# A change to a kernel

A Trainium2 kernel in raw Bass. Each change is traced through the code before it is run; then its result is given, and at the end why.

## The inputs

From the reference program:

~~~python
D_MODEL = 2048
BATCH = 1
SEQ = 256
DEPTH = 1
CHUNK = 64
Q_BLOCK = 128
D_PLE = 256
EPS = 1e-6
POOL_WIDTH = D_MODEL // 2
POOL_WINDOWS = (2, 4, 8, 16)
POOL_GROUPS = len(POOL_WINDOWS)
POOL_GROUP_WIDTH = POOL_WIDTH // POOL_GROUPS
V_HEAD = 128
MLA_HEADS = (D_MODEL // 2) // V_HEAD
MLA_WIDTH = MLA_HEADS * V_HEAD
QK_NOPE = 128
QK_ROPE = 64
QK_HEAD = QK_NOPE + QK_ROPE
Q_LORA = 512
KV_LORA = 512
ROPE_THETA = 10000.0
MIX_WIDTH = POOL_WIDTH + MLA_WIDTH
IN_COLS = POOL_WIDTH + Q_LORA + KV_LORA + QK_ROPE
PEER_HEADS = 8
PEER_NKEYS = 128
PEER_EXPERTS = PEER_NKEYS * PEER_NKEYS
PEER_DKEY = 256
PEER_HALF = PEER_DKEY // 2
PEER_TOPK = 16
PEER_TOK_BLOCK = 128
N_ATT_HEADS = 8
HEAD_DIM = 128
ATT_WIDTH = N_ATT_HEADS * HEAD_DIM
MOBA_BLOCK = 256
MOBA_TOPK = 3
Q_CHUNK = 128
N_SGU_GROUPS = 8
SGU_GROUP_DIM = 128
SGU_WIDTH = N_SGU_GROUPS * SGU_GROUP_DIM
SGU_CHUNK = 128
IN_WIDTH = 4 * ATT_WIDTH + 3 * SGU_WIDTH + 2 * D_MODEL
NEG_INF = -1e30
def setup_inputs(seed=0):
    out = dict(first_inputs(seed))
    for name, value in second_inputs(seed + 1).items():
        if name != "x":
            out[name + "_2"] = value
    return out
def setup_inputs(seed=0):
    import zlib
    import numpy as np
    out = dict(_drawn_inputs(seed))
    spreads = {}
    factors = {'mix_norm_gain': 3.028,
     'q_lat_gain': 8.0,
     'kv_lat_gain': 6.671,
     'q_norm_gain': 8.0,
     'k_norm_gain': 7.377,
     'ple_norm_gain': 193.078,
     'norm_g_2': 8.0,
     'q_norm_g_2': 34.932,
     'k_norm_g_2': 90.876,
     'sgu_norm_g_2': 24.292,
     'b_spatial_2': 9.861,
     'ffn_norm_gain': 4.114}
    for name, (base, spread) in spreads.items():
        noise = np.random.default_rng([zlib.crc32(name.encode()), seed]).standard_normal(out[name].shape)
        drawn = base * np.exp(spread * noise) if base else spread * noise
        out[name] = __import__('jax').numpy.asarray(drawn.astype(out[name].dtype))
    for name, factor in factors.items():
        out[name] = (out[name] * factor).astype(out[name].dtype)
    return out
~~~

## The kernel

This version passes the check below. Parts that the changes do not touch are left out, as marked.

~~~python
from contextlib import ExitStack
import numpy as np
import concourse.bass as bass
from concourse import mybir
F32, F32R = mybir.dt.float32, mybir.dt.float32r
I32, U32 = mybir.dt.int32, mybir.dt.uint32
ALU, ACT = mybir.AluOpType, mybir.ActivationFunctionType
AX = mybir.AxisListType.X
S = 256
NT = 2
D = 2048
DK = 16
EPS = 1e-6
POOL_W, POOL_WINDOWS = 1024, (2, 4, 8, 16)
NH, QN, QR, LORA = 8, 128, 64, 512
# ... lines 16 to 19 left out
CW = 2048
NC = 512
RAW = 4
SPL = 2
GR = 8
UNITS = 16
LAG = 1
DIAGS = 8
TAIL = UNITS - LAG
# ... lines 29 to 43 stand in the diff
SLOT_OF = [slot_of_row(n) for n in range(len(ROW_ORDER))]
ROW_ROUND = [SLOT_OF[:n + 1].count(SLOT_OF[n]) for n in range(len(ROW_ORDER))]
# ... lines 46 to 48 left out
RSTD = 0
KEYS = 41
C_IN, C_ROPE, C_POOL, C_UQ, C_UKV, C_OUT, C_KEYS, C_PQ, C_PROJ, C_GATE, C_IN2, C_MERGE, C_OUT2, CHUNKS = (
# ... lines 52 to 63 stand in the diff
for _n, _w in (("mix", 16), ("ffn", 16), ("ple", 16), ("norm2", 16), ("pool_scale", 8), ("q_lat", 4), ("kv_lat", 4),
# ... lines 65 to 75 left out
SIGNALS = (
# ... lines 77 to 79 left out
    "pool_mm", "pool_hi", "pool_lo", "ypool_mm", "ypool_hi", "ypool_lo",
# ... lines 81 to 87 stand in the diff
    "pv2_mm", "pv2_out", "att_T", "att_hi", "att_lo", "ws_ok",
# ... lines 89 to 92 left out
def build(nc, x, cols, rows, positions, ffn_gain, pool_op, p_t, w_spatial_t, weights, expert_u, expert_v, out):
    with ExitStack() as ctx:
        def sb(name, shape, dt=F32):
            return ctx.enter_context(nc.sbuf_tensor(name, shape, dt))
        def placed():
            return -(-nc.sbuf_base // 32) * 32
        def over(name, base, at, shape, dt=F32R):
# ... lines 100 to 108 stand in the diff
        h = sb("h", [128, NT, D])
        W_at = placed()
        W = sb("W", [128, 20736])
        colv = sb("colv", [128, N_COLS])
        rowv = sb("rowv", [128, N_ROWS])
        ident = sb("ident", [128, 128])
        mask = sb("mask", [128, 2, 256])
        tmp = sb("tmp", [128, 1024])
        pos = sb("pos", [128, NT], I32)
        trig = sb("trig", [128, 2, NT, 32])
        st = sb("st", [128, 96])
        idx = sb("idx", [128, NT, 128], I32)
        gate = sb("gate", [128, NT, 128])
        act = sb("act", [128, NT, 128])
        ps = ctx.enter_context(nc.psum_tensor("ps", [128, 8, 512], F32))
# ... lines 124 to 139 left out
        def two(ap, g):
            return ap[:, 2 * g:2 * g + 2, :].rearrange("p k s -> p (k s)")
        xh = xT[:, 0, :].rearrange("p (k s) -> p k s", k=DK)
        xl = xT[:, 1, :].rearrange("p (k s) -> p k s", k=DK)
# ... lines 144 to 154 left out
        KH, KL = over("KH", W_at, 16384, [CW]), over("KL", W_at, 18432, [CW])
        ropeT = W[0:QR, 20480:20480 + S]
        xn = w(0, NT, D)
        ffn_row = W[:, 14336:14336 + D]
        qb = w(4096, NT, NC)
        qh, ql = over("qh", W_at, 6144, [4, S]), over("ql", W_at, 7168, [4, S])
        s0 = [W[:, 5120:5120 + NC], W[:, 5632:5632 + NC]]
        s1 = W[:, 12288:12288 + D]
        pTs = w(6144, 2, S)
# ... lines 164 to 170 stand in the diff
        sg = tmp[:, :].rearrange("p (t n) -> p t n", t=NT)
# ... lines 172 to 178 left out
        sTh, sTl = over("sTh", W_at, 0, [8, S]), over("sTl", W_at, 7 * AW, [8, S])
        def part2(t, s, n=1):
# ... lines 181 to 187 stand in the diff
            return sem[f"evac{b % 2}"], b // 2 + 1
# ... lines 189 to 205 left out
        two_heads = Topk(2, 0)
        one_head = Topk(1, 256)
        s_now = tmp[:, 0:256]
        def rows_used(eng, n):
            kind, unit, j = ROW_ORDER[n]
            if kind == "u":
                eng.wait_ge(sem["u_used"], 16 * unit + j + 1)
            else:
# ... lines 214 to 219 stand in the diff
            def load_x(part):
                cs = slice(part * NC, (part + 1) * NC)
                for t in range(NT):
                    sp.dma_start(h[:, t, cs], x[t * 128:(t + 1) * 128, cs]).then_inc(sem[f"load_x{part}"], 16)
            load_x(0)
            load_x(1)
            for c in range(CHUNKS):
# ... lines 227 to 229 left out
                if RAW_BEFORE[c] is not None:
# ... lines 231 to 237 stand in the diff
            g.wait_ge(sem["consts"], 1)
            g.affine_select(out=ident[:, :], in_=tmp[:, 0:128], compare_op=ALU.is_equal, fill=0.0, base=0,
# ... lines 240 to 244 left out
                            pattern=[[-1, 128]], channel_multiplier=1).then_inc(sem["consts"], 1)
# ... lines 246 to 262 stand in the diff
            g.affine_select(out=heads(wsT, 8), in_=heads(wsT, 8), compare_op=ALU.is_ge, fill=0.0, base=0,
                            pattern=[[0, 8], [1, 128]], channel_multiplier=-1).then_inc(sem["ws_ok"], 1)
        def tensor_program(pe):
            def matmul3(o, a, b, start, stop):
                pe.matmul(o, a[0], b[0], start=start, stop=False)
                pe.matmul(o, a[0], b[1], start=False, stop=False)
                return pe.matmul(o, a[1], b[0], start=False, stop=stop)
            def block_step(b, c, qn, n_q, q0=0, cols_n=NC, lhs=None, bank=None):
# ... lines 271 to 277 stand in the diff
                    cs = slice(k * cols_n, (k + 1) * cols_n)
                    return pe.matmul(ps[:, (banks_of(b) if bank is None else bank) + t, 0:cols_n], x[:, q0 + qn * 4 + k, s], w_[:, cs], start=start, stop=stop)
                pe.wait_ge(sem["hi_done"], c + 1)
# ... lines 281 to 284 left out
                m.then_inc(sem["hi_used"], 1)
                pe.wait_ge(sem["lo_done"], c + 1)
# ... lines 287 to 289 left out
                m.then_inc(sem["used"], 1)
# ... lines 291 to 300 left out
            def entry(e, part, src=h_of):
                for g in (2 * part, 2 * part + 1):
                    if g >= 4:
                        pe.wait_ge(sem["turned_lo"], 8 * e + g - 3)
                    turn(4 + g % 4, src, g, sem["turned"])
            def entry_ready(e, part):
                pe.wait_ge(sem["turned_lo"], 8 * e + 2 * part + 2)
# ... lines 308 to 352 left out
                    pe.wait_ge(sem["squared"], 2)
# ... lines 354 to 368 left out
            pe.wait_ge(sem["hi_done"], C_ROPE + 1)
# ... lines 370 to 373 left out
            m.then_inc(sem["hi_used"], 1)
            pe.wait_ge(sem["lo_done"], C_ROPE + 1)
            for k in range(DK):
                m = pe.matmul(rope_at, rlo[:, k * QR:(k + 1) * QR], xh[:, k, :], start=False, stop=(k == DK - 1))
            m.then_inc(sem["used"], 1)
# ... lines 379 to 381 left out
            pe.wait_ge(sem["lo_done"], C_POOL + 1)
# ... lines 383 to 389 left out
            pe.transpose(ps[:, 4, 0:128], ident[:, :], ident[:, :]).then_inc(sem["used"], 1)
# ... lines 391 to 455 left out
            for n in range(4):
                block_step(B_OUT + n, C_OUT + 8 + 2 * n, 0, 2, q0=8)
                if n:
                    pe.wait_ge(evac_of(B_OUT + n - 1)[0], evac_of(B_OUT + n - 1)[1])
                    entry(E_FFN, n - 1)
                block_step(B_OUT + n, C_OUT + 9 + 2 * n, 1, 2, q0=8)
# ... lines 462 to 484 stand in the diff
                            m = pe.transpose(ps[:, 2 + g, (2 * k + t) * 128:(2 * k + t + 1) * 128],
                                             qb[:, t, (2 * g + k) * 128:(2 * g + k + 1) * 128], ident[:, :])
                    m.then_inc(sem["query_T"], 1)
            def query_scores(n):
                pe.wait_ge(sem["query_lo"], 2 * n + 2)
                for t in range(NT):
                    for k in range(4):
                        s = slice(t * 128, (t + 1) * 128)
                        c = slice((4 * n + k) * 128, (4 * n + k + 1) * 128)
                        m = matmul3(ps[:, 2 + t, k * 128:(k + 1) * 128], (qh[:, k, s], ql[:, k, s]), (KH[:, c], KL[:, c]), start=True, stop=True)
                    m.then_inc(sem["query_mm"], 1)
# ... lines 496 to 502 stand in the diff
                for n in range(2):
                    b = B_PROJ + 2 * c + n
                    pe.wait_ge(evac_of(b - 2)[0], evac_of(b - 2)[1])
                    for t in range(NT):
                        for k in range(2):
                            cs = slice((n * 2 + k) * NC, (n * 2 + k + 1) * NC)
# ... lines 509 to 520 stand in the diff
                if unit == NH:
                    pe.wait_ge(evac_of(B_PROJ + 2)[0], evac_of(B_PROJ + 2)[1])
                    pe.wait_ge(evac_of(B_PROJ + 3)[0], evac_of(B_PROJ + 3)[1])
                for j in range(16):
# ... lines 525 to 527 left out
                    for b in banks:
                        last = UNITS - 1 if b < 2 else TAIL - 1
# ... lines 530 to 542 stand in the diff
            pe.wait_ge(sem["peer_in"], 8)
            entry(E_PLE, 1)
            for n in range(4):
                for qn in range(4):
# ... lines 547 to 551 left out
                    if n == 3 and qn in (1, 2, 3):
                        if qn == 1:
                            pe.wait_ge(sem["squared"], 6)
# ... lines 555 to 678 left out
        def scalar_program(a):
# ... lines 680 to 685 left out
                        a.wait_ge(sem["used"], SPLIT_BEFORE[c] + 1)
                    else:
                        a.wait_ge(sem["hi_used"], HI_USED[SPLIT_BEFORE[c]])
                        a.wait_ge(sem["lo_done"], SPLIT_BEFORE[c] + 1)
                a.activation(split_into(c)[0], raw[:, RAW_OF[c], :], ACT.Copy).then_inc(sem["hi_done"], 1)
            def entry(e, part, used):
                a.wait_ge(sem["used"], used)
# ... lines 693 to 702 left out
            def square_rows(e, t):
                if t == 0:
                    a.wait_ge(sem["turned_lo"], 8 * e + 8)
                if t:
                    a.wait_ge(sem["squared"], 2 * e + 1)
                a.activation(junk, h[:, t, :], ACT.Square, accum_out=st[:, RSTD + t:RSTD + t + 1]).then_inc(sem["squared"], 1)
            def root(n_mean, ap, mean, done):
                a.wait_ge(sem[mean], n_mean)
                a.activation(ap, ap, ACT.Sqrt).then_inc(sem[done], 1)
# ... lines 712 to 746 left out
            a.wait_ge(sem["used"], C_ROPE + 1)
# ... lines 748 to 800 left out
            a.wait_ge(sem["used"], C_OUT)
            for (dst, g, gain), n in zip(puts, (2, 4, 6, 8, 10, 12)):
                a.wait_ge(sem["head_T"], n)
                s = 1.0 if gain is None else colv[:, gain:gain + 1]
                a.activation(dst[:, g * 512:(g + 1) * 512], ps[:, 4 + g % 4, :], ACT.Copy, scale=s).then_inc(sem["head_put_a"], 1)
# ... lines 806 to 816 left out
            for k in range(0, NH, 2):
                a.wait_ge(sem["prob_T"], k + 1)
                a.activation(pT[:, k, :], ps[:, 4 + k % 4, 0:384], ACT.Copy).then_inc(sem["prob_put_a"], 1)
                if k == 2:
                    split(33)
            a.wait_ge(sem["used"], C_UKV + 4)
# ... lines 823 to 863 stand in the diff
                ap = gate[:, 0, 32 * k:32 * k + 32] if k < 4 else gate[:, 1, :]
                a.wait_ge(sem["gate_in"], k + 1)
                a.activation(ap, ap, ACT.Exp).then_inc(sem["gate_exp"], 1)
# ... lines 867 to 870 left out
            def proj_out(c):
                for n in range(2):
                    b = B_PROJ + 2 * c + n
                    a.wait_ge(*((sem["proj_mm"], c + 1) if n == 0 else (sem["used"], C_PROJ + c + 1)))
# ... lines 875 to 921 stand in the diff
                a.wait_ge(sem["used"], last + 1)
# ... lines 923 to 926 left out
                m.then_inc(evac_of(b)[0], 1)
            for n in range(4):
                for qn in range(4):
# ... lines 930 to 938 left out
                    if n == 0 and qn == 3:
                        root(3, st[:, RSTD:RSTD + NT], "mean_ok", "root_ok")
                        a.wait_ge(sem["rstd_ok"], 3)
# ... lines 942 to 998 left out
                    a.wait_ge(sem["rstd_ok"], 4)
# ... lines 1000 to 1043 left out
        def vector_program(v):
            steps = [0]
            def own(ins):
                ins.then_inc(sem["v_step"], 1)
                steps[0] += 1
                return steps[0]
            def settled(n=None):
                v.wait_ge(sem["v_step"], n or steps[0])
            def split(c):
                hi, lo = split_into(c)
                v.wait_ge(sem["hi_done"], c + 1)
                if c >= SPL and c != C_KEYS:
                    v.wait_ge(sem["used"], SPLIT_BEFORE[c] + 1)
                v.tensor_tensor(lo, raw[:, RAW_OF[c], :], hi.bitcast(F32), ALU.subtract).then_inc(sem["lo_done"], 1)
# ... lines 1058 to 1069 left out
            def row_rstd(e):
                ss = st[:, RSTD:RSTD + NT]
                v.wait_ge(sem["squared"], 2 * e + 2)
                v.tensor_scalar(ss, ss, 1.0 / D, EPS, ALU.mult, ALU.add).then_inc(sem["mean_ok"], 1)
                v.wait_ge(sem["root_ok"], e + 1)
                v.reciprocal(ss, ss).then_inc(sem["rstd_ok"], 1)
                v.wait_ge(sem["rstd_ok"], e + 1)
            def scaled_out(b, c, dst, scale, cols_n=NC):
                v.wait_ge(sem["used"], c + 1)
# ... lines 1079 to 1082 left out
                v.wait_ge(sem["used"], c + 1)
# ... lines 1084 to 1295 left out
            for g in range(NH // 2):
                v.wait_ge(sem["pv_hi"], g + 1)
                v.tensor_tensor(two(xl[:, 8:16, :], g), ps[:, 6 + g % 2, :], two(xh[:, 8:16, :], g).bitcast(F32),
                                ALU.subtract).then_inc(sem["pv_lo"], 1)
            for n in range(4):
                split(34 + 2 * n)
                if n:
                    entry(E_FFN, n - 1)
# ... lines 1304 to 1326 stand in the diff
                        lambda s_, o, i: v.max_index(i[:, 0:8], o[:, 0:8], s_),
# ... lines 1328 to 1335 left out
            def best_keys(tk, scores, best, best_f, between):
                top16([(scores[:, k, j, :], best[:, k, j, :], tk.best_u[:, k, j, :]) for k in range(tk.nh) for j in range(2)], between)
                settled()
                own(v.tensor_copy(best_f, tk.best_u))
# ... lines 1340 to 1369 left out
            def gates_in(t, cs):
                n = (cs.stop - cs.start) // 16
                g3 = heads(gate[:, t, cs], n)
                settled()
                own(v.tensor_copy(st[:, 72:72 + n].unsqueeze(2), g3[:, :, 0:1]))
                settled()
                v.tensor_tensor(g3, g3, per_head(st[:, 72:72 + n], n, 16), ALU.subtract).then_inc(sem["gate_in"], 1)
# ... lines 1377 to 1386 left out
            def unit_weights(unit):
                t, cs = unit // NH, slice(16 * (unit % NH), 16 * (unit % NH) + 16)
                v.wait_ge(sem["act_ok"], unit + 1)
                v.tensor_tensor(act[:, t, cs], act[:, t, cs], gate[:, t, cs], ALU.mult).then_inc(sem["w_ok"], 1)
            def dot(unit, j):
                t, n, c = unit // NH, ROW_AT["u", unit, j], 16 * (unit % NH) + j
                row_landed(v, n)
                slot = slots[SLOT_OF[n]]
                v.tensor_tensor_reduce(slot, slot, xn[:, t, :], 1.0, 0.0, ALU.mult, ALU.add, act[:, t, c:c + 1]).then_inc(sem["u_used"], 1)
            def peer_in(t, bank, b):
                cs = slice(b * NC, (b + 1) * NC)
# ... lines 1398 to 1439 stand in the diff
                best_keys(one_head, s1[:, n * 256:(n + 1) * 256].rearrange("p (h a b) -> p h a b", h=1, a=2),
                          best1v[:, n:n + 1], best1_fv[:, n:n + 1], nothing)
# ... lines 1442 to 1465 stand in the diff
                    if p == 7 and j == 6:
# ... lines 1467 to 1471 left out
            v.wait_ge(sem["v_used"], 16 * TAIL)
# ... lines 1473 to 1580 left out
                    v.wait_ge(sem["used"], c + 1)
# ... lines 1582 to 1586 left out
                    v.wait_ge(sem["used"], c + 1)
# ... lines 1588 to 1641 left out
def blocks_of(wt):
    K, N = wt.shape
    return wt.reshape(K // 512, 4, 128, N // NC, NC).transpose(3, 0, 2, 1, 4).reshape(-1, 128, CW)
def kernel(**inputs):
# ... lines 1646 to 1651 left out
    rope = np.zeros((128, CW), f32)
# ... lines 1653 to 1665 stand in the diff
    cols = np.concatenate([col(a["mix_norm_gain"]), col(a["ffn_norm_gain"]), col(a["ple_norm_gain"]), col(a["norm_g_2"]), col(a["pool_scale"]),
# ... lines 1667 to 1672 left out
    for g, win in enumerate(POOL_WINDOWS):
        for t in range(S):
            lo = max(0, t - win + 1)
# ... lines 1676 to 1690 left out
~~~

## The check

Each version is built for the chip and then run in the instruction-level simulator with its race detector on. The run must end, and the outputs must be finite and agree with the reference within bounds. A version can fail by a data race, a semaphore race, a deadlock, NaN or inf, wrong values, a read of memory that it has not written, or a refusal by the build. The simulator fills memory that was never written with NaN and refuses most reads of bytes that still belong to an earlier tile.

## Change 1, to the kernel above

~~~diff
--- before.py
+++ after.py
@@ -29,15 +29,17 @@
 ROW_ORDER = ([("u", unit, j) for unit in range(LAG) for j in range(16)]
              + [(kind, unit, j) for p in range(UNITS) for j in range(16) for kind, unit in (("u", p + LAG), ("v", p)) if unit < UNITS])
 ROW_AT = {what: n for n, what in enumerate(ROW_ORDER)}
-FEW_ROWS = 48
+FEW_ROWS = ROW_AT["u", 4, 0]
 LAST_ROWS = 16
-SCHEDULE = (["d", "", "", "d", "", "", "", "d", "", "d", "", "", ""],
-            ["rw", "r", "rd", "r", "rd", "r", "rd", "rr", "rd", "rr", "r", "rr", "r"],
-            ["rw", "r", "r", "ro", "r", "rs", "r", "rr", "r", "rr", "r", "rr", "r"],
-            ["rw", "r", "r", "ro", "r", "r", "r", "rr", "r", "rr", "r", "rr", "r"])
+SCHEDULE = {
+    "head": ["r", "r", "", "r", "", "r", "", "r", "", "r", "", "r", "r"],
+    1: ["r", "", "r", "", "r", "", "r", "r", "", "r", "r", "r", ""],
+    2: ["r", "rd", "r", "r", "rd", "r", "r", "rd", "r", "r", "rd", "r", "rr"],
+    3: ["r", "r", "r", "r", "r", "r", "r", "r", "r", "r", "r", "r", ""],
+}
 def slot_of_row(n):
     if n < FEW_ROWS:
-        return n % 4
+        return (0, 1, 2, 3, 8, 9)[n % 6]
     if n >= len(ROW_ORDER) - LAST_ROWS:
         return (0, 1, 4, 5, 6, 7)[n % 6]
     return n % GR
@@ -52,12 +54,14 @@
     0, 16, 17, 18, 21, 25, 41, 42, 58, 60, 76, 132, 180, 196)
 B_IN, B_ROPE, B_UQ, B_UKV, B_POOL, B_OUT, B_PQ, B_PROJ, B_GATE, B_IN2, B_MERGE, B_OUT2 = (
     0, 4, 5, 8, 12, 16, 20, 24, 28, 32, 46, 62)
-TWO_RAW = range(C_PQ + 6, C_GATE + 2)
+TWO_RAW = range(C_PQ + 4, C_GATE + 2)
+ONE_SPLIT = range(C_PQ + 4, C_PROJ)
 RAW_OF = [c % 2 if c in TWO_RAW else c % RAW for c in range(CHUNKS)]
 RAW_ROUND = [RAW_OF[:c + 1].count(RAW_OF[c]) for c in range(CHUNKS)]
 RAW_BEFORE = [max((b for b in range(c) if RAW_OF[b] == RAW_OF[c]), default=None) for c in range(CHUNKS)]
 OTHER_CHUNKS = (C_POOL, C_KEYS, C_PROJ, C_PROJ + 1)
-SPLIT_BEFORE = [c - 2 * SPL if c - SPL == C_KEYS else c - SPL for c in range(CHUNKS)]
+BUF_OF = [0 if c in ONE_SPLIT else c % SPL for c in range(CHUNKS)]
+SPLIT_BEFORE = [max((b for b in range(c) if BUF_OF[b] == BUF_OF[c] and b != C_KEYS), default=None) for c in range(CHUNKS)]
 HI_USED = [sum(b not in OTHER_CHUNKS for b in range(c + 1)) for c in range(CHUNKS)]
 E_MIX, E_FFN, E_PLE, E_NORM2, E_MERGED = range(5)
 COLS, _at = {}, 0
@@ -81,7 +85,7 @@
     "head_sq", "head_mean", "head_root", "heads_ok", "head_T", "head_put_v", "head_put_a",
     "score_mm", "score_masked", "score_max", "score_exp", "prob_ok", "prob_T", "prob_put_v", "prob_put_a",
     "pv_mm", "pv_hi", "pv_lo",
-    "proj_mm", "query_T", "query_hi", "query_lo", "query_mm", "query_out", "pT_hi", "pT_lo", "chosen",
+    "proj_mm", "ffn_sq", "half_out", "query_T", "query_hi", "query_lo", "query_mm", "query_out", "pT_hi", "pT_lo", "chosen",
     "idx1_ok", "u_used", "v_used", "tail_used", "gate_in", "gate_exp", "act_ok", "w_ok", "diag_ok", "peer_in", "emb_ok",
     "grp_sq", "grp_mean", "grp_root", "grp_ok", "silu_a", "head2_T", "head2_put_v", "head2_put_a",
     "score2_mm", "score2_masked", "score2_max", "score2_exp", "prob2_ok", "prob2_T", "prob2_put_v", "prob2_put_a",
@@ -100,9 +104,11 @@
             return nc.alloc_sbuf_tensor_at(name, [128] + shape, dt, offset=base + 4 * at)
         sem = {n: ctx.enter_context(nc.semaphore(n)) for n in SIGNALS}
         landed = [ctx.enter_context(nc.semaphore(f"landed{r}")) for r in range(RAW)]
-        row_in = [ctx.enter_context(nc.semaphore(f"row_in{r}")) for r in range(GR)]
+        row_in = [ctx.enter_context(nc.semaphore(f"row_in{r}")) for r in range(GR + 2)]
         raw = sb("raw", [128, RAW, CW])
+        whi_at = placed()
         whi = sb("whi", [128, SPL, CW], F32R)
+        wlo_at = placed()
         wlo = sb("wlo", [128, SPL, CW], F32R)
         xT_at = placed()
         xT = sb("xT", [128, 2, DK * S], F32R)
@@ -164,7 +170,8 @@
         pTh, pTl = over("pTh", W_at, 6656, [2, S]), over("pTl", W_at, 7168, [2, S])
         proj = w(16384, NT, D)
         xT_rows = over("xT_rows", xT_at, 0, [4, D], F32)
-        slots = [W[:, 8192:8192 + D], W[:, 10240:10240 + D], raw[:, 2, :], raw[:, 3, :]] + [xT_rows[:, r, :] for r in range(4)]
+        slots = [W[:, 8192:8192 + D], W[:, 10240:10240 + D], raw[:, 2, :], raw[:, 3, :]] + [xT_rows[:, r, :] for r in range(4)] + [
+            over("whi_row", whi_at, CW, [D], F32)[:, :], over("wlo_row", wlo_at, CW, [D], F32)[:, :]]
         diag = w(14336, DIAGS, 128)
         best1, best1_f = W[:, 15360:15616], W[:, 15616:15872]
         junk = ps[:, 4:8, :].rearrange("p a b -> p (a b)")
@@ -181,7 +188,7 @@
             return B[:, t, s * AW:(s + n) * AW]
         o2 = [part2(0, 0), part2(1, 0)]
         def split_into(c):
-            return (KH[:, :], KL[:, :]) if c == C_KEYS else (whi[:, c % SPL, :], wlo[:, c % SPL, :])
+            return (KH[:, :], KL[:, :]) if c == C_KEYS else (whi[:, BUF_OF[c], :], wlo[:, BUF_OF[c], :])
         def banks_of(b):
             return 2 * (b % 2)
         def evac_of(b):
@@ -214,6 +221,8 @@
                 eng.wait_ge(sem["v_used"], 16 * unit + j + 1)
                 if unit >= TAIL:
                     eng.wait_ge(sem["tail_used"], 16 * (unit - TAIL) + j + 1)
+        def slot_left(eng, slot):
+            rows_used(eng, max(n for n in range(len(ROW_ORDER)) if SLOT_OF[n] == slot))
         def row_landed(eng, n):
             eng.wait_ge(row_in[SLOT_OF[n]], 16 * ROW_ROUND[n])
         def sync_program(sp):
@@ -231,7 +240,7 @@
                     sp.wait_ge(sem["lo_done"], RAW_BEFORE[c] + 1)
                 if c == TWO_RAW.stop:
                     for slot in (2, 3):
-                        rows_used(sp, max(n for n in range(len(ROW_ORDER)) if SLOT_OF[n] == slot))
+                        slot_left(sp, slot)
                 sp.dma_start(raw[:, RAW_OF[c], :], weights[c]).then_inc(landed[RAW_OF[c]], 16)
         def gpsimd_program(g):
             g.memset(tmp[:, 0:128], 1.0).then_inc(sem["consts"], 1)
@@ -246,17 +255,19 @@
             def gather(dst, table, t, c, signal):
                 g.indirect_dma_start(dst, None, table[:, :],
                                      bass.IndirectOffsetOnAxis(idx[:, t, c:c + 1], 0)).then_inc(signal, 16)
-            g.wait_ge(sem["lo_done"], TWO_RAW.start)
+            g.wait_ge(sem["lo_done"], C_PQ + 2)
             for n, (kind, unit, j) in enumerate(ROW_ORDER):
                 if ROW_BEFORE[n] is not None:
                     rows_used(g, ROW_BEFORE[n])
+                if n == 4:
+                    g.wait_ge(sem["used"], C_PQ + 4)
                 if n == FEW_ROWS:
                     g.wait_ge(sem["used"], C_PROJ)
                 if kind == "u" and j == 0:
                     if unit >= NH:
                         g.wait_ge(sem["idx1_ok"], unit - NH + 1)
-                    elif unit % 2 == 0:
-                        g.wait_ge(sem["chosen"], unit // 2 + 1)
+                    elif unit < 2 or unit % 2 == 0:
+                        g.wait_ge(sem["chosen"], (1, 2, 3, 3, 4, 4, 5, 5)[unit])
                 t, c = unit // NH, 16 * (unit % NH) + j
                 gather(slots[SLOT_OF[n]], expert_u if kind == "u" else expert_v, t, c, row_in[SLOT_OF[n]])
             g.wait_ge(sem["load_ws"], 16)
@@ -271,7 +282,7 @@
                 lh, ll = lhs or (xh, xl)
                 if qn == 0 and b >= 2:
                     pe.wait_ge(evac_of(b - 2)[0], evac_of(b - 2)[1])
-                hi, lo = whi[:, c % SPL, :], wlo[:, c % SPL, :]
+                hi, lo = whi[:, BUF_OF[c], :], wlo[:, BUF_OF[c], :]
                 nk = 4 if cols_n == NC else DK
                 def product(k, t, x, w_, start, stop):
                     s = slice(t * 128, (t + 1) * 128)
@@ -462,23 +473,51 @@
             pe.wait_ge(sem["lo_done"], C_KEYS + 1)
             pe.wait_ge(sem["turned_lo"], 8 * E_FFN + 5)
             pe.transpose(ps[:, 4, 0:128], ident[:, :], ident[:, :]).then_inc(sem["used"], 1)
+            def half_step(g, i, between):
+                c = C_PQ + 2 * g + i
+                hi, lo = whi[:, BUF_OF[c], :], wlo[:, BUF_OF[c], :]
+                def product(k, t, x, w_, start, stop):
+                    return pe.matmul(ps[:, t, g * 256:(g + 1) * 256], x[:, 8 * i + k, t * 128:(t + 1) * 128], w_[:, k * 256:(k + 1) * 256],
+                                     start=start, stop=stop)
+                pe.wait_ge(sem["hi_done"], c + 1)
+                for k in range(8):
+                    if k in between:
+                        between[k]()
+                    for t in range(NT):
+                        product(k, t, xh, hi, i == 0 and k == 0, False)
+                        m = product(k, t, xl, hi, False, False)
+                m.then_inc(sem["hi_used"], 1)
+                pe.wait_ge(sem["lo_done"], c + 1)
+                for k in range(8):
+                    for t in range(NT):
+                        m = product(k, t, xh, lo, False, i == 1 and k == 7)
+                m.then_inc(sem["used"], 1)
+            def last_entry():
+                pe.wait_ge(evac_of(B_OUT + 3)[0], evac_of(B_OUT + 3)[1])
+                entry(E_FFN, 3)
+            def head_turn(g):
+                if g == 0:
+                    pe.wait_ge(sem["half_out"], 1)
+                else:
+                    pe.wait_ge(evac_of(B_PQ)[0], evac_of(B_PQ)[1])
+                    pe.wait_ge(sem["query_out"], 2)
+                for k in range(2):
+                    for t in range(NT):
+                        m = pe.transpose(ps[:, 2 + g, (2 * k + t) * 128:(2 * k + t + 1) * 128],
+                                         qb[:, t, (2 * g + k) * 128:(2 * g + k + 1) * 128], ident[:, :])
+                m.then_inc(sem["query_T"], 1)
+            def head_scores(g):
+                pe.wait_ge(sem["query_lo"], g + 1)
+                for t in range(NT):
+                    for k in (2 * g, 2 * g + 1):
+                        s, c = slice(t * 128, (t + 1) * 128), slice(k * 128, (k + 1) * 128)
+                        m = matmul3(ps[:, 2 + t, c], (qh[:, k, s], ql[:, k, s]), (KH[:, c], KL[:, c]), start=True, stop=True)
+                    m.then_inc(sem["query_mm"], 1)
             def query_step(i):
-                if i == 0:
-                    entry_ready(E_FFN, 0)
-                if i < 3:
-                    entry_ready(E_FFN, i)
-                if i == 3:
-                    entry_ready(E_FFN, 3)
                 block_step(B_PQ + i // 4, C_PQ + i, i % 4, 4, bank=0)
-                if i == 1:
-                    pe.wait_ge(evac_of(B_OUT + 3)[0], evac_of(B_OUT + 3)[1])
-                    entry(E_FFN, 3)
             def query_turn(n):
                 pe.wait_ge(evac_of(B_PQ + n)[0], evac_of(B_PQ + n)[1])
-                if n == 0:
-                    pe.wait_ge(evac_of(B_OUT + 3)[0], evac_of(B_OUT + 3)[1])
-                else:
-                    pe.wait_ge(sem["query_out"], 2 * n)
+                pe.wait_ge(sem["query_out"], 2 * n + 2)
                 for g in range(2):
                     for k in range(2):
                         for t in range(NT):
@@ -496,7 +535,7 @@
             def proj_step(c):
                 if c == 0:
                     pe.wait_ge(sem["pT_lo"], 1)
-                    pe.wait_ge(sem["query_out"], 8)
+                    pe.wait_ge(sem["query_out"], 10)
                     pe.wait_ge(evac_of(B_PQ + 3)[0], evac_of(B_PQ + 3)[1])
                 pe.wait_ge(sem["lo_done"], C_PROJ + c + 1)
                 hi, lo = whi[:, (C_PROJ + c) % SPL, :], wlo[:, (C_PROJ + c) % SPL, :]
@@ -509,12 +548,16 @@
                             m = matmul3(ps[:, banks_of(b) + t, :], (pTh[:, k, t * 128:(t + 1) * 128], pTl[:, k, t * 128:(t + 1) * 128]),
                                         (hi[:, cs], lo[:, cs]), start=(k == 0), stop=(k == 1))
                     m.then_inc(sem["proj_mm"] if n == 0 else sem["used"], 1)
-            for n in range(3):
-                for i in range(4 * n, 4 * n + 4):
-                    query_step(i)
-                query_turn(n)
-                query_scores(n)
-            pe.wait_ge(sem["squared"], 4)
+            entry_ready(E_FFN, 1)
+            half_step(0, 0, {3: last_entry})
+            entry_ready(E_FFN, 2)
+            half_step(0, 1, {4: lambda: entry_ready(E_FFN, 3)})
+            half_step(1, 0, {3: lambda: head_turn(0), 6: lambda: head_scores(0)})
+            half_step(1, 1, {})
+            head_turn(1)
+            head_scores(1)
+            query_step(4)
+            query_step(5)
             for unit in range(UNITS):
                 t = unit // NH
                 banks = range(4) if unit < TAIL else range(2)
@@ -530,13 +573,17 @@
                         m = pe.matmul(ps[:, (4 if t == 0 else 0) + b, :], diag[:, i % DIAGS, :], slots[SLOT_OF[n]][:, b * NC:(b + 1) * NC],
                                       start=(unit % NH == 0 and j == 0), stop=(unit == (last if t else NH - 1) and j == 15))
                     m.then_inc(sem["v_used"], 1)
-                    if unit == 0 and j in (1, 4, 7, 10):
-                        query_step(12 + j // 3)
-                    if unit == 1 and j == 1:
-                        query_turn(3)
-                    if unit == 1 and j == 4:
-                        query_scores(3)
-                    if unit == 4 and j in (3, 9):
+                    if unit == 0 and j in (0, 2):
+                        query_step(6 + j // 2)
+                    if unit == 1 and j in (2, 5, 8, 11):
+                        query_step(8 + j // 3)
+                    if unit == 2 and j in (4, 7, 10, 13):
+                        query_step(11 + j // 3)
+                    if (unit, j) in ((0, 4), (1, 13), (3, 0)):
+                        query_turn((unit + 3) // 2 if unit else 1)
+                    if (unit, j) in ((0, 6), (1, 15), (3, 2)):
+                        query_scores((unit + 3) // 2 if unit else 1)
+                    if unit == 5 and j in (3, 9):
                         proj_step(j // 9)
             pe.wait_ge(sem["peer_in"], 7)
             entry(E_PLE, 0)
@@ -823,41 +870,61 @@
             for g in range(NH // 2):
                 a.wait_ge(sem["pv_mm"], g + 1)
                 a.activation(two(xh[:, 8:16, :], g), ps[:, 6 + g % 2, :], ACT.Copy).then_inc(sem["pv_hi"], 1)
+            def ffn_squares(n):
+                for t in range(NT):
+                    if n + t:
+                        a.wait_ge(sem["ffn_sq"], 2 * n + t)
+                    a.activation(tmp[:, 0:NC], h[:, t, n * NC:(n + 1) * NC], ACT.Square,
+                                 accum_out=st[:, 16 + 4 * t + n:17 + 4 * t + n]).then_inc(sem["ffn_sq"], 1)
             for n in range(4):
                 split(34 + 2 * n)
                 if n:
                     entry(E_FFN, n - 1, C_OUT + 9 + 2 * n)
                 split(35 + 2 * n)
+                if n:
+                    ffn_squares(n - 1)
             load("ffn", ffn_row, ffn_gain.broadcast_to([128, D]))
             split(42)
+            split(43)
+            a.wait_ge(*evac_of(B_OUT + 3))
+            ffn_squares(3)
+            entry(E_FFN, 3, C_KEYS + 1)
+            split(44)
+            root(2, st[:, RSTD:RSTD + NT], "mean_ok", "root_ok")
+            split(45)
+            a.wait_ge(sem["rstd_ok"], 2)
             def query_step(i):
-                split(43 + i)
-                if i == 1:
-                    entry(E_FFN, 3, C_KEYS + 1)
-                    square_rows(E_FFN, 0)
-                if i == 2:
-                    square_rows(E_FFN, 1)
-                if i == 3:
-                    root(2, st[:, RSTD:RSTD + NT], "mean_ok", "root_ok")
-                    a.wait_ge(sem["rstd_ok"], 2)
+                split(C_PQ + i)
+            def head_out(g):
+                a.wait_ge(sem["used"], C_PQ + 2 * g + 2)
+                cs = slice(g * 256, (g + 1) * 256)
+                for t in range(NT):
+                    m = a.activation(qb[:, t, cs], ps[:, t, cs], ACT.Copy, scale=st[:, RSTD + t:RSTD + t + 1])
+                m.then_inc(evac_of(B_PQ)[0] if g else sem["half_out"], 1)
+            def head_turn(g):
+                a.wait_ge(sem["query_T"], g + 1)
+                a.activation(two(qh, g), ps[:, 2 + g, :], ACT.Copy).then_inc(sem["query_hi"], 1)
+            def head_scores(g):
+                cs = slice(g * 256, (g + 1) * 256)
+                for t in range(NT):
+                    a.wait_ge(sem["query_mm"], 2 * g + t + 1)
+                    a.activation((s1 if t else s0[0])[:, cs], ps[:, 2 + t, cs], ACT.Copy).then_inc(sem["query_out"], 1)
             def query_block_out(n):
                 a.wait_ge(sem["used"], C_PQ + 4 * n + 4)
-                if n:
-                    a.wait_ge(sem["query_T"], 2 * n)
+                a.wait_ge(sem["query_T"], 2 * n)
                 for t in range(NT):
                     m = a.activation(qb[:, t, :], ps[:, t, :], ACT.Copy, scale=st[:, RSTD + t:RSTD + t + 1])
                 m.then_inc(evac_of(B_PQ + n)[0], 1)
             def query_turn(n):
                 for g in range(2):
                     a.wait_ge(sem["query_T"], 2 * n + g + 1)
-                    if n:
-                        a.wait_ge(sem["query_mm"], 2 * n)
+                    a.wait_ge(sem["query_mm"], 2 * n + 2)
                     a.activation(two(qh, g), ps[:, 2 + g, :], ACT.Copy).then_inc(sem["query_hi"], 1)
             def query_scores(n):
                 for t in range(NT):
-                    a.wait_ge(sem["query_mm"], 2 * n + t + 1)
+                    a.wait_ge(sem["query_mm"], 2 * n + t + 3)
                     if t == 0 and n >= 2:
-                        a.wait_ge(sem["chosen"], n - 1)
+                        a.wait_ge(sem["chosen"], n)
                     dst = s1[:, n * NC:(n + 1) * NC] if t else s0[n % 2]
                     a.activation(dst, ps[:, 2 + t, :], ACT.Copy).then_inc(sem["query_out"], 1)
             def gate_exps(k):
@@ -875,47 +942,54 @@
                     for t in range(NT):
                         m = a.activation(proj[:, t, (2 * c + n) * NC:(2 * c + n + 1) * NC], ps[:, banks_of(b) + t, :], ACT.Copy)
                     m.then_inc(evac_of(b)[0], 1)
-            for n in range(3):
-                for i in range(4 * n, 4 * n + 4):
-                    query_step(i)
-                query_block_out(n)
-                query_turn(n)
-                query_scores(n)
-                if n == 1:
-                    gate_exps(0)
+            for g in range(2):
+                head_out(g)
+                head_turn(g)
+                head_scores(g)
+            query_step(4)
+            gate_exps(0)
+            query_step(5)
             for unit in range(UNITS):
                 t = unit // NH
                 gelu_unit(unit)
+                if unit == 0:
+                    query_step(6)
+                if unit in (1, 3, 4):
+                    gate_exps((unit + 2) // 2 if unit > 1 else 1)
                 a.wait_ge(sem["w_ok"], unit + 1)
                 for j in range(16):
                     i, c = 16 * unit + j, 16 * (unit % NH) + j
                     if i >= DIAGS:
                         a.wait_ge(sem["v_used"], i - DIAGS + 1)
                     a.activation(diag[:, i % DIAGS, :], ident[:, :], ACT.Copy, scale=act[:, t, c:c + 1]).then_inc(sem["diag_ok"], 1)
-                    if unit == 0 and j in (1, 4, 7, 10):
-                        query_step(12 + j // 3)
-                    if unit == 1 and j == 3:
-                        query_turn(3)
-                    if unit == 1 and j == 6:
-                        query_scores(3)
-                    if unit in (1, 2, 3) and j == 1:
-                        gate_exps(unit)
-                    if unit == 3 and j == 0:
-                        a.wait_ge(sem["query_mm"], 8)
+                    if unit == 0 and j == 1:
+                        query_step(7)
+                    if unit == 1 and j in (1, 4, 7, 10):
+                        query_step(8 + j // 3)
+                    if unit == 2 and j in (3, 6, 9, 12):
+                        query_step(11 + j // 3)
+                    if (unit, j) in ((0, 4), (1, 12), (2, 15)):
+                        query_block_out(unit + 1)
+                    if (unit, j) in ((0, 4), (1, 13), (3, 0)):
+                        query_turn((unit + 3) // 2 if unit else 1)
+                    if (unit, j) in ((0, 6), (1, 15), (3, 2)):
+                        query_scores((unit + 3) // 2 if unit else 1)
+                    if unit == 4 and j == 0:
+                        a.wait_ge(sem["query_mm"], 10)
                         a.wait_ge(sem["query_lo"], 8)
                         load("p", pTs, p_t.rearrange("p (k s) -> p k s", k=2))
-                    if unit == 3 and j == 8:
+                    if unit == 4 and j == 8:
                         a.wait_ge(sem["load_p"], 16)
                         a.activation(pTh[:, :, :], pTs, ACT.Copy).then_inc(sem["pT_hi"], 1)
-                        split(59)
-                    if unit == 4 and j in (8, 14):
+                        split(C_PROJ)
+                        slot_left(a, 8)
+                        split(C_PROJ + 1)
+                    if unit == 5 and j in (8, 14):
                         proj_out(j // 14)
-                    if unit == 5 and j in (2, 8):
+                    if unit == 6 and j in (2, 8):
                         split(60 + j // 8)
                     if unit == 7 and j == 4:
                         gate_exps(4)
-                if unit == 0:
-                    query_block_out(3)
             entry(E_PLE, 0, C_GATE)
             entry(E_PLE, 1, C_GATE)
             def sigmoids(b, last, sg_free, n):
@@ -1304,23 +1378,31 @@
                 split(35 + 2 * n)
                 residual_in(B_OUT + n, C_OUT + 9 + 2 * n, slice(n * NC, (n + 1) * NC))
             split(42)
+            split(43)
+            v.wait_ge(sem["ffn_sq"], 8)
+            own(v.tensor_reduce(st[:, RSTD:RSTD + NT], st[:, 16:24].rearrange("p (t n) -> p t n", t=NT), AX, ALU.add))
+            settled()
+            v.tensor_scalar(st[:, RSTD:RSTD + NT], st[:, RSTD:RSTD + NT], 1.0 / D, EPS, ALU.mult, ALU.add).then_inc(sem["mean_ok"], 1)
+            entry(E_FFN, 3)
+            split(44)
+            v.wait_ge(sem["root_ok"], 2)
+            v.reciprocal(st[:, RSTD:RSTD + NT], st[:, RSTD:RSTD + NT]).then_inc(sem["rstd_ok"], 1)
+            v.wait_ge(sem["rstd_ok"], 2)
+            split(45)
             def query_step(i):
-                split(43 + i)
-                if i == 1:
-                    entry(E_FFN, 3)
-                if i == 3:
-                    row_rstd(E_FFN)
+                split(C_PQ + i)
+            def head_turn(g):
+                v.wait_ge(sem["query_hi"], g + 1)
+                v.tensor_tensor(two(ql, g), ps[:, 2 + g, :], two(qh, g).bitcast(F32), ALU.subtract).then_inc(sem["query_lo"], 1)
             def query_turn(n):
                 for g in range(2):
                     v.wait_ge(sem["query_hi"], 2 * n + g + 1)
                     v.tensor_tensor(two(ql, g), ps[:, 2 + g, :], two(qh, g).bitcast(F32), ALU.subtract).then_inc(sem["query_lo"], 1)
-            for i in range(4):
-                query_step(i)
-            query_turn(0)
-            v.wait_ge(sem["load_ffn"], 16)
-            v.wait_ge(*evac_of(B_OUT + 3))
-            for t in range(NT):
-                own(v.scalar_tensor_tensor(xn[:, t, :], h[:, t, :], st[:, RSTD + t:RSTD + t + 1], ffn_row, ALU.mult, ALU.mult))
+            def normed_rows():
+                v.wait_ge(sem["load_ffn"], 16)
+                v.wait_ge(*evac_of(B_OUT + 3))
+                for t in range(NT):
+                    own(v.scalar_tensor_tensor(xn[:, t, :], h[:, t, :], st[:, RSTD + t:RSTD + t + 1], ffn_row, ALU.mult, ALU.mult))
             def top16(sets, between):
                 last = [steps[0]] * len(sets)
                 todo = [lambda s_, o, i: v.max(o[:, 0:8], s_),
@@ -1398,42 +1480,73 @@
                 v.tensor_tensor(h[:, t, cs], ps[:, bank + b, :], h[:, t, cs], ALU.add).then_inc(sem["peer_in"], 1)
             def pair_cols(n):
                 return slice(32 * n, 32 * n + 32)
-            def at_step(n):
-                todo = iter(SCHEDULE[n])
-                chunks = iter(range(4, 8) if n == 0 else range(12, 16))
-                rows_ = iter(range(16))
-                def go():
-                    for what in next(todo):
-                        if what == "d":
-                            query_step(next(chunks))
-                        elif what == "s":
-                            query_turn(n + 1)
-                        elif what == "w":
-                            unit_weights(n - 1)
-                        elif what == "o":
-                            gates_out(0, pair_cols(n - 1), n - 1)
-                        else:
-                            dot(n, next(rows_))
-                return go
-            for n in range(4):
-                hd, go = 2 * n, at_step(n)
-                v.wait_ge(sem["query_out"], 2 * n + 1)
-                best_keys(two_heads, s0[n % 2].rearrange("p (h a b) -> p h a b", h=2, a=2), two_heads.best, two_heads.best_f, go)
-                best_experts(two_heads, two_heads.best, two_heads.best_f, idx[:, 0, hd * 16:(hd + 2) * 16].rearrange("p (h a) -> p h a", h=2),
-                             gate[:, 0, hd * 16:(hd + 2) * 16], go, sem["chosen"])
-                gates_in(0, pair_cols(n))
-                if n == 0:
-                    query_turn(1)
-                    for j in range(16):
-                        dot(0, j)
-                        if j == 1:
-                            gates_out(0, pair_cols(0), 0)
-                        if j in (2, 5, 8, 11):
-                            query_step(8 + j // 3)
-                        if j == 14:
-                            query_turn(2)
             def nothing():
                 pass
+            def at_step(what, unit, row, chunk):
+                todo, rows_, chunks = iter(SCHEDULE[what]), iter(range(row, 16)), iter(range(chunk, chunk + 4))
+                def go():
+                    for do in next(todo):
+                        if do == "d":
+                            query_step(next(chunks))
+                        else:
+                            dot(unit, next(rows_))
+                return go
+            def choose_head(g, go):
+                v.wait_ge(sem["query_out"], 2 * g + 1)
+                cs = slice(g * 16, (g + 1) * 16)
+                best_keys(one_head, s0[0][:, g * 256:(g + 1) * 256].rearrange("p (h a b) -> p h a b", h=1, a=2), one_head.best, one_head.best_f, go)
+                best_experts(one_head, one_head.best, one_head.best_f, idx[:, 0, cs].unsqueeze(1), gate[:, 0, cs], go, sem["chosen"])
+            def choose_pair(n, go):
+                cs = pair_cols(n)
+                v.wait_ge(sem["query_out"], 2 * n + 3)
+                best_keys(two_heads, s0[n % 2].rearrange("p (h a b) -> p h a b", h=2, a=2), two_heads.best, two_heads.best_f, go)
+                best_experts(two_heads, two_heads.best, two_heads.best_f, idx[:, 0, cs].rearrange("p (h a) -> p h a", h=2), gate[:, 0, cs], go, sem["chosen"])
+                gates_in(0, cs)
+            head_turn(0)
+            choose_head(0, nothing)
+            head_turn(1)
+            normed_rows()
+            choose_head(1, at_step("head", 0, 0, 0))
+            gates_in(0, pair_cols(0))
+            for j in range(8, 16):
+                dot(0, j)
+                if j in (9, 12):
+                    query_step(4 + j // 12)
+                if j == 11:
+                    gates_out(0, pair_cols(0), 0)
+            for j in range(8):
+                dot(1, j)
+                if j == 0:
+                    unit_weights(0)
+                if j in (0, 2):
+                    query_step(6 + j // 2)
+                if j == 5:
+                    query_turn(1)
+            choose_pair(1, at_step(1, 1, 8, 0))
+            for j in range(16):
+                dot(2, j)
+                if j == 0:
+                    unit_weights(1)
+                if j == 3:
+                    gates_out(0, pair_cols(1), 1)
+                if j in (1, 4, 7, 10):
+                    query_step(8 + j // 3)
+                if j == 13:
+                    query_turn(2)
+            for j in range(2):
+                dot(3, j)
+                if j == 0:
+                    unit_weights(2)
+            choose_pair(2, at_step(2, 3, 2, 12))
+            for j in range(4):
+                dot(4, j)
+                if j == 0:
+                    unit_weights(3)
+                if j == 1:
+                    query_turn(3)
+                if j == 2:
+                    gates_out(0, pair_cols(2), 2)
+            choose_pair(3, at_step(3, 4, 4, 0))
             best1v = best1.rearrange("p (n a b) -> p n a b", n=NH, a=2)
             best1_fv = best1_f.rearrange("p (n a b) -> p n a b", n=NH, a=2)
             def keys_later(n):
@@ -1442,24 +1555,26 @@
             def experts_later(n):
                 best_experts(one_head, best1v[:, n:n + 1], best1_fv[:, n:n + 1], idx[:, 1, n * 16:(n + 1) * 16].unsqueeze(1),
                              gate[:, 1, n * 16:(n + 1) * 16], nothing, sem["idx1_ok"])
-            v.wait_ge(sem["query_out"], 8)
-            for p in range(3, TAIL):
+            v.wait_ge(sem["query_out"], 10)
+            for p in range(4, TAIL):
                 for j in range(16):
                     dot(p + LAG, j)
                     if j == 0:
                         unit_weights(p)
-                    if p == 3 and j == 4:
+                    if p == 4 and j == 4:
                         gates_out(0, pair_cols(3), 3)
-                    if 3 <= p < 7:
-                        if j in (2, 8):
-                            keys_later(2 * (p - 3) + j // 8)
-                        if j in (5, 11):
-                            experts_later(2 * (p - 3) + j // 11)
-                    if p == 3 and j == 13:
+                    if p < 7:
+                        if j in (1, 6, 11) and 3 * (p - 4) + j // 5 < NH:
+                            keys_later(3 * (p - 4) + j // 5)
+                        if j in (3, 8, 13) and 3 * (p - 4) + j // 5 < NH:
+                            experts_later(3 * (p - 4) + j // 5)
+                    if p == 4 and j == 14:
                         v.wait_ge(sem["pT_hi"], 1)
                         v.tensor_tensor(pTl[:, :, :], pTs, pTh[:, :, :].bitcast(F32), ALU.subtract).then_inc(sem["pT_lo"], 1)
-                        split(59)
-                    if p == 5 and j in (4, 10):
+                        split(C_PROJ)
+                        slot_left(v, 9)
+                        split(C_PROJ + 1)
+                    if p == 6 and j in (4, 10):
                         split(60 + j // 10)
                     if p == 7 and j == 1:
                         gates_in(1, slice(0, 128))
@@ -1653,13 +1768,15 @@
     rope[:, :DK * QR] = w_in[:, D:].reshape(DK, 128, QR).transpose(1, 0, 2).reshape(128, DK * QR)
     pool = a["w_pool"].reshape(4, 2, 128, 256).transpose(2, 0, 1, 3).reshape(1, 128, CW)
     keys = np.stack([a["sub_k1"], a["sub_k2"]], 1).transpose(3, 0, 1, 2).reshape(1, 128, CW)
+    w_pq = a["w_pq"]
+    first = w_pq[:, :NC].reshape(2, 8, 128, 2, 256).transpose(3, 0, 2, 1, 4).reshape(4, 128, CW)
     proj = a["w_ple_proj"].reshape(2, 128, 4, NC).transpose(1, 2, 0, 3).reshape(128, 2, CW).transpose(1, 0, 2)
     n = AW
     ga, gb = blocks_of(w_in_2[:, 7 * n:7 * n + D]), blocks_of(w_in_2[:, 7 * n + D:])
     pa, pb = blocks_of(a["w_proj_a_2"]), blocks_of(a["w_proj_b_2"])
     merge = [c for i in range(4) for c in (ga[4 * i:4 * i + 4], pa[2 * i:2 * i + 2], gb[4 * i:4 * i + 4], pb[2 * i:2 * i + 2])]
     weights = np.concatenate([blocks_of(w_in[:, :D]), rope[None], pool, blocks_of(a["w_uq"]), blocks_of(a["w_ukv"]),
-                              blocks_of(a["w_out"][:POOL_W]), blocks_of(a["w_out"][POOL_W:]), keys, blocks_of(a["w_pq"]), proj, blocks_of(a["w_ple_gate"]),
+                              blocks_of(a["w_out"][:POOL_W]), blocks_of(a["w_out"][POOL_W:]), keys, first, blocks_of(w_pq[:, NC:]), proj, blocks_of(a["w_ple_gate"]),
                               blocks_of(w_in_2[:, :7 * n])] + merge + [blocks_of(a["w_out_2"])])
     def col(v):
         return v.reshape(-1, 128).T
~~~

### Trace

1. The diff, hunk by hunk.
 - `FEW_ROWS` becomes `ROW_AT["u", 4, 0]`; early rows use slots 0,1,2,3,8,9; `SCHEDULE` is rekeyed.
 - `TWO_RAW` starts at `C_PQ + 4`; `ONE_SPLIT`, `BUF_OF` and a new `SPLIT_BEFORE` appear.
 - `SIGNALS` gains `ffn_sq` and `half_out`; `row_in` grows by two; slots 8 and 9 alias `whi`/`wlo` buffer 1.
 - `slot_left` is added; the gather waits on `lo_done`, `used` and `chosen` change.
 - PE: `half_step`, `last_entry`, `head_turn` and `head_scores` on banks 0 to 7; the unit loop is rescheduled.
 - ACT: `ffn_squares` replaces `square_rows(E_FFN, ...)`; `head_out` and others are added.
 - DVE: the mean square is reduced from `st[:, 16:24]`; top-k order changes.
 - Host: the first 512 columns of `w_pq` are repacked.

2. Rows. `ROW_ORDER` has 16 entries, then 32 per p, so `("u",4,0)` is n = 16 + 96 = 112. Slot 8 takes n%6 = 4, the last being n = 106 (u, unit 3, j 13); slot 9 ends at n = 107 (v, unit 2, j 13). Do these overwrite live split weights? Chunk 45 is the last in buffer 1 before chunk 59, since 46 to 57 are in `ONE_SPLIT` and 58 is even. `if n == 4: g.wait_ge(sem["used"], C_PQ + 4)` is used ≥ 46, so chunk 45's matmuls are done. Chunk 59 is written after `slot_left(a, 8)` (u_used ≥ 62) and `slot_left(v, 9)` (v_used ≥ 46). Both values are reached before unit 4 is finished, so this closes.

3. Raw slots 2 and 3. Chunks 42 and 43 sit there; 44 and 45 use 0 and 1, and 46 to 61 use c%2. `g.wait_ge(sem["lo_done"], C_PQ + 2)` is 44, so both have been split. The first gather further waits for `chosen` 1. Rows from n = 112 overlay xT after used ≥ 58; chunk 57 is `query_step(15)` at unit 2, j 13, needing only rows below 112. No cycle there.

4. `chosen`: heads 0 and 1 give 1 and 2, the pairs give 3, 4, 5. The gather tuple (1,2,3,3,4,4,5,5) agrees.

5. New start of the query phase. `half_step(0,0)` handles chunk 42, waits `entry_ready(E_FFN, 1)` (turned_lo ≥ 12, k 0 to 7), and calls `last_entry` at k = 3. `half_step(0,1)` waits part 2 for k 8 to 11 and part 3 at k = 4. ACT reaches `entry(E_FFN, 3, ...)` after `split(43)`, the wait for `evac_of(B_OUT + 3)` and `ffn_squares(3)`. DVE waits `ffn_sq` 8, sets `mean_ok`, then does its entry. No cycle.

6. `ffn_squares`: `tmp[:, 0:NC]` is rewritten by ACT after waiting `ffn_sq` ≥ 2n+t, so each write follows the previous one. For n below 3, h columns come from `residual_in`, ordered through evac, the PE transpose and ACT's entry. DVE waits for all 8 before reading `st[:, 16:24]`. Other uses of `tmp` in this stretch lie in left-out lines.

7. PSUM banks of the half steps. The write is `ps[:, t, g * 256:(g + 1) * 256]`: banks 0 and 1 for both g. g = 0 fills columns 0:256, g = 1 columns 256:512. The reader of g = 0 is ACT's `head_out(0)`: `a.wait_ge(sem["used"], C_PQ + 2)`, used ≥ 44, then it reads `ps[:, t, 0:256]` for t = 0, 1 and increments `half_out`.
 What holds PE off these banks during that read? After `half_step(0, 1, ...)` raises used to 44, PE goes into `half_step(1, 0, {3: lambda: head_turn(0), ...})`. Its only initial wait is hi_done ≥ 45, chunk 44. ACT issues `split(44)` before `head_out(0)`, so that is met by the time ACT reads. The wait on `half_out` is inside `head_turn(0)`, called at k = 3. So k = 0, 1, 2 run with no order against ACT: 3 × 2 × 2 = 12 matmuls, 6 into bank 0 and 6 into bank 1.

8. Could earlier waits delay ACT or PE into a safe order? ACT does `root`, `split(45)`, `rstd_ok` 2, and then waits for used 44. `rstd_ok` needs DVE's `split(44)`, which waits used ≥ 43, before `half_step(0,1)` finishes; ACT is therefore likely already waiting when used reaches 44. Both engines leave on the same increment: ACT reads bank 0 while PE writes bank 0.
 The columns are disjoint, so do they count as separate? The Trainium skill's PSUM page says that two engines on one bank and one 32-partition quadrant collide, disjoint columns included, with a TensorE write against a ScalarE read raising `PSUM_COLLISION`. Both cover 128 partitions. This is an unordered bank conflict.

9. Accumulate flags in the same place: `i == 0 and k == 0` starts g = 1 and clears the bank's written bits, not data. Group g = 0 is complete by then, so its sums survive; the values themselves are not harmed by that.

10. Banks 2 and 3: `head_turn(0)` writes bank 2 after `half_out`; `head_scores(0)` waits `query_lo` 1, so bank 2's readers are done. `head_turn(1)` waits `query_out` 2 before bank 3. `head_scores(1)` waits `query_lo` 2. These close at bank level.

11. Removed block: `square_rows(E_FFN, 0)` and `(E_FFN, 1)` each incremented `squared`. Who supplies counts 3 and 4 now? `ffn_squares` increments only `ffn_sq`. PE's wait on 4 was removed, but unchanged lines keep `pe.wait_ge(sem["squared"], 6)` in the gate loop, `a.wait_ge(sem["squared"], 2 * e + 1)` and `v.wait_ge(sem["squared"], 2 * e + 2)`. With E_MIX giving 2, a call for E_PLE (e = 2) has t = 0 making 3, then t = 1 waits for 5 on ACT, whose own square is the next increment. The calls for E_PLE are left out, but the visible PE wait of 6 has lost two increments. This stops the run in the gate phase.

12. Host packing: `first` is reshaped to (K half, k, 128, g, 256) and transposed to (g, half, 128, k, 256), matching `c = C_PQ + 2 * g + i` and `w_[:, k * 256:...]`. It closes.

13. Ranking. Step 7's conflict on banks 0 and 1 arises at the first query half. Step 11's missing increments hang the kernel much later, in the PLE gate. The race detector should meet the bank conflict first; if it were to judge by bytes only, the hang would follow. The forecast is a data race, with deadlock as the alternative.

Verdict before the run: it fails with a data race (chance of passing: 3 in 100).

### Result

The version failed with a data race.

~~~text
PsumBankConflict: PSUM bank conflict (core 0): Activation READ(ps) and the earlier PE WRITE(ps) both use PSUM bank 0, partitions 0-31, and nothing orders them: the earlier instruction is PE instruction #1366 and engine Activation is only synchronized with PE instructions through #1356.
Prior Instruction I-4081 :  PE Matmult out=[dt.float32@ps_set+256:[[4096, 128], [1, 256]]] in=[dt.float32r@whi_set+512:[[4096, 128], [1, 256]], dt.float32r@xT_set+4608:[[8192, 128], [1, 128]]] start_tensor_calc=False stop_tensor_calc=False tile_size=(128, 128) tile_position=(0, 0) 
Current Instruction I-10498 : ACT Activation wait:S[used]>=44 out=[dt.float32@W_set+4096:[[20736, 128], [1, 256]]] in=[dt.float32@ps_set:[[4096, 128], [1, 256]], 0, dt.float32@st_set:[[96, 128], [1, 1]], 0] func=ActivationFunctionType.Copy 
~~~

## Trying a fix

Step 7 found it: Activation #I-10498 is `head_out(0)` reading bank 0 on used 44; PE matmul I-4081, at ps+256, is `half_step(1, 0)`. Banks 4 and 5 for `g = 1` keep the overlap. Step 11's two missing `squared` increments are restored on the last `ffn_squares`.

~~~diff
--- before.py
+++ after.py
@@ -478,5 +478,5 @@
                 hi, lo = whi[:, BUF_OF[c], :], wlo[:, BUF_OF[c], :]
                 def product(k, t, x, w_, start, stop):
-                    return pe.matmul(ps[:, t, g * 256:(g + 1) * 256], x[:, 8 * i + k, t * 128:(t + 1) * 128], w_[:, k * 256:(k + 1) * 256],
+                    return pe.matmul(ps[:, 4 * g + t, g * 256:(g + 1) * 256], x[:, 8 * i + k, t * 128:(t + 1) * 128], w_[:, k * 256:(k + 1) * 256],
                                      start=start, stop=stop)
                 pe.wait_ge(sem["hi_done"], c + 1)
@@ -873,8 +873,10 @@
             def ffn_squares(n):
                 for t in range(NT):
-                    if n + t:
+                    if n == 3 and t == 1:
+                        a.wait_ge(sem["squared"], 2 * E_FFN + 1)
+                    elif n + t:
                         a.wait_ge(sem["ffn_sq"], 2 * n + t)
                     a.activation(tmp[:, 0:NC], h[:, t, n * NC:(n + 1) * NC], ACT.Square,
-                                 accum_out=st[:, 16 + 4 * t + n:17 + 4 * t + n]).then_inc(sem["ffn_sq"], 1)
+                                 accum_out=st[:, 16 + 4 * t + n:17 + 4 * t + n]).then_inc(sem["squared" if n == 3 else "ffn_sq"], 1)
             for n in range(4):
                 split(34 + 2 * n)
@@ -900,5 +902,5 @@
                 cs = slice(g * 256, (g + 1) * 256)
                 for t in range(NT):
-                    m = a.activation(qb[:, t, cs], ps[:, t, cs], ACT.Copy, scale=st[:, RSTD + t:RSTD + t + 1])
+                    m = a.activation(qb[:, t, cs], ps[:, 4 * g + t, cs], ACT.Copy, scale=st[:, RSTD + t:RSTD + t + 1])
                 m.then_inc(evac_of(B_PQ)[0] if g else sem["half_out"], 1)
             def head_turn(g):
@@ -1380,5 +1382,5 @@
             split(42)
             split(43)
-            v.wait_ge(sem["ffn_sq"], 8)
+            v.wait_ge(sem["squared"], 2 * E_FFN + 2)
             own(v.tensor_reduce(st[:, RSTD:RSTD + NT], st[:, 16:24].rearrange("p (t n) -> p t n", t=NT), AX, ALU.add))
             settled()
~~~

Banks 4 and 5 were last read by the FFN entry, which PE has awaited through `turned_lo` 16, and `head_turn(1)` waits for the second copy before the unit loop writes them. `ffn_sq` ends at 6 and `squared` reaches 4 after the last two squares, so the later waits for 5 and 6 can be met. The risk that remains is a left-out use of `tmp` or `st[:, 16:24]`, or an ordering fault in the new row schedule. Chance of passing: 74 in 100.

The patched version failed with a data race.

~~~text
RaceCondition: Single-core race (core 0)
READ(W) without proper synchronization with prior op WRITE(W) which is DVE instruction #273, but this READ is only synchronized with DVE instructions through #272.
Prior Instruction I-12527 : DVE TensorScalarPtr wait:S[evac1]>=10 out=[dt.float32@W_set:[[20736, 128], [1, 2048]]] in=[dt.float32@h_set:[[4096, 128], [1, 2048]], dt.float32@st_set:[[96, 128], [1, 1]], dt.float32@W_set+14336:[[20736, 128], [1, 2048]]] op0=AluOpType.mult reverse0=False op1=AluOpType.mult reverse1=False apply_transpose=False is_tensor_scalar_addr=False is_scalar_tensor_tensor=True is_tensor_tensor_scan=False negate_second_output=False  update:S[v_step]++1
[cut]
~~~

### A second try, on top of the first

The first fault is gone: the bank conflict no longer shows, and another one that it hid now does. The prior write is DVE instruction #273, `normed_rows` for t = 0: its output starts at W_set, which is `xn[:, 0, :]`. The message is cut before the reader, likely `dot(0, 0)`, synchronized only through #272. Change 1 put `choose_head(1, at_step("head", 0, 0, 0))` right after `normed_rows()`, and the first entry of `SCHEDULE["head"]` is "r", a `dot` that reads `xn`. It waits for its gathered row only. The old order began with "d", a split. Both writes raise `v_step` through `own`, but nothing waits on it before that dot. The repair has to supply that wait; at the end of `normed_rows` it covers both halves of `xn` and every later dot.

~~~diff
--- before.py
+++ after.py
@@ -1406,4 +1406,5 @@
                 for t in range(NT):
                     own(v.scalar_tensor_tensor(xn[:, t, :], h[:, t, :], st[:, RSTD + t:RSTD + t + 1], ffn_row, ALU.mult, ALU.mult))
+                settled()
             def top16(sets, between):
                 last = [steps[0]] * len(sets)
~~~

`settled()` waits for `v_step` at the current step count, so both writes of `xn` are complete before any dot. Every counted step is already issued on DVE, so this wait cannot deadlock, and no count changes. The remaining risk is a further fault that this one hid: the new gather slots 8 and 9, the unit schedule, or the `squared` counts, which the run may not have reached yet. Chance of passing: 77 in 100.

The patched version passed the check.

The runs confirm both orders: banks 4 and 5 for `g = 1`, and the wait for `xn`. The `squared` hunk was not tested alone, and its need rests on left-out calls. The patch cures both faults; it gives up no overlap between the query halves. The added `settled()` holds all DVE work after `normed_rows()`, `choose_head(1, ...)` included, until both writes of `xn` are complete. Waiting for `half_out` before `half_step(1, 0, ...)` would also do, at the cost of that overlap. The patched version was not run on a chip.

## Why change 1 failed

Two engines conflict by bank and quadrant, as the Trainium skill's PSUM page says, disjoint columns included. Before the change, in the query blocks, banks 0 and 1 were read only after a block's fourth chunk, and `query_turn` waited for that read before PE wrote them again.

A chip would be harmed wherever the two accesses overlap in time: that page measures a TensorE write against a ScalarE read as `PSUM_COLLISION`, with mostly wrong read data.

The second rule is that program order on one engine does not complete a write before the next instruction reads it. The Trainium skill's VectorE page measures stale reads between two consecutive DVE operations without a semaphore. It also measures that one intervening DVE operation removes them, and here the write for `t = 1` stands between the reported write and any dot, so a stale read of `xn[:, 0, :]` on a chip is not shown; the wait is what guarantees the order. `own` only raises `v_step`; `settled()` is the wait. Before the change, `SCHEDULE[0]` held no "r", so the first dot came only after `best_keys` and `gates_in` for the first pair. Both call `settled()`, in printed lines, after the writes of `xn` were counted, so the wait stood there. The second try names only the "d" at the start of the old order, but that split was not what ordered the dot.

The trace in hindsight. Steps 7 and 8 decided the first failure: the 12 unordered matmuls, 6 per bank, include the reported one.

Step 8 is wrong in "Both engines leave on the same increment": PE raises `used` and does not wait on it; its opening wait is `hi_done` ≥ 45.

Step 11's fault stands in the printed counts but was not run alone. The call for E_PLE is left out, though PE's wait for `squared` 6 is printed. In the patched version `ffn_squares(3)` raises `squared` to 3 and 4, and DVE waits for 4. Step 6 rests partly on left-out lines for the order behind `h`. Step 1 is wrong in "on banks 0 to 7": the printed lines put those helpers on banks 0 to 3 and, through `turn(4 + g % 4, ...)` in `last_entry`, on 6 and 7.

No step looks at the order between `normed_rows()` and the dots that read `xn`. The failing run stopped before it, and the first try's run brought it out.

The result settles step 13's doubt whether the detector judges by bytes only: it judges by bank.

To carry over. When a change splits one PSUM output into column halves evacuated at different times, check that the next half's first matmul waits for the other engine's read of that bank, or that the halves lie in different banks. When it moves a reader closer to a write on the same engine, check that a wait that covers that write, or an explicit drain, still stands between them.
